# A change to a kernel

A Trainium2 kernel in Tile. Each change is traced through the code before it is run; then its result is given, and at the end why.

## The inputs

From the reference program:

~~~python
D_MODEL = 1024
BATCH = 1
SEQ = 256
DEPTH = 1
HEAD_DIM = 64
MOBA_HEADS = 8
FOX_HEADS = 8
A_WIDTH = MOBA_HEADS * HEAD_DIM
B_WIDTH = FOX_HEADS * HEAD_DIM
ROPE_DIM = HEAD_DIM // 4
ROPE_THETA = 500000.0
MOBA_BLOCK = 256
MOBA_TOPK = 3
MOBA_Q_CHUNK = 64
Q_BLOCK = 128
FORGET_BIAS_CENTER = 3.0
PEER_HEADS = 8
PEER_NKEYS = 128
PEER_NEXPERTS = PEER_NKEYS * PEER_NKEYS
PEER_KEY_DIM = 256
PEER_HALF = PEER_KEY_DIM // 2
PEER_TOPK = 16
PEER_TOKEN_CHUNK = 128
IN_COLS = 3 * A_WIDTH + 3 * B_WIDTH + FOX_HEADS + 2 * D_MODEL
RMS_EPS = 1e-6
DEPTH_2 = 2
CHUNK = 64
N_META = 16
N_A = DEPTH_2 // 2
N_B = DEPTH_2 - N_A
D_FF = 2816
POOL_WINDOWS = (2, 4, 8, 16)
N_POOL_GROUPS = len(POOL_WINDOWS)
POOL_GROUP = D_MODEL // N_POOL_GROUPS
N_HEADS = 8
QK_NOPE = 64
QK_ROPE = 32
V_HEAD = 64
KV_RANK = 256
Q_RANK = 384
ROPE_THETA_2 = 10000.0
EPS = 1e-6
_drawn_inputs = setup_inputs
def setup_inputs(seed=0):
    out = dict(first_inputs(seed))
    for name, value in second_inputs(seed + 1).items():
        if name != "x":
            out[name + "_2"] = value
    return out
def setup_inputs(seed=0):
    import zlib
    import numpy as np
    out = dict(_drawn_inputs(seed))
    spreads = {}
    factors = {'norm_mix_g': 2.83,
     'kv_in_norm_2': 3.988,
     'kv_latent_norm_2': 4.242,
     'q_latent_norm_2': 5.737}
    for name, (base, spread) in spreads.items():
        noise = np.random.default_rng([zlib.crc32(name.encode()), seed]).standard_normal(out[name].shape)
        drawn = base * np.exp(spread * noise) if base else spread * noise
        out[name] = __import__('jax').numpy.asarray(drawn.astype(out[name].dtype))
    for name, factor in factors.items():
        out[name] = (out[name] * factor).astype(out[name].dtype)
    return out
~~~

## The kernel

This version passes the check below. Parts that the changes do not touch are left out, as marked.

~~~python
import math
from contextlib import ExitStack
import concourse.bass as bass
import concourse.tile as tile
from concourse import mybir
from concourse._compat import with_exitstack
F32 = mybir.dt.float32
F32R = mybir.dt.float32r
BF = mybir.dt.bfloat16
U32 = mybir.dt.uint32
AF = mybir.ActivationFunctionType
OP = mybir.AluOpType
AX = mybir.AxisListType
PSUM = bass.MemoryType.PSUM
D = 1024
C8 = 8
T1 = 256
META = 16
T2 = T1 + META
FF = 2816
NF = FF // 128
EPS = 1e-6
NEG = -1.0e30
LOW = -3.0e38
NK = 128
TOPK = 16
ROUTE_US = 1.25
GATE_RATE = 0.95
WARM = 27
NS0 = 24
MORE = 3
PAIRS = [(a, b) for a in range(16) for b in range(16) if (a + 1) * (b + 1) <= 16]
NPAIR = len(PAIRS)
GAINS = ["mix", "ffn", "fin", "f1_0", "m_0", "f2_0", "kvin", "f1_1", "m_1", "f2_1", "final", "pscale"]
GOFF = {n: 8 * i for i, n in enumerate(GAINS)}
GOFF["kvl"] = 8 * len(GAINS)
GOFF["ql"] = GOFF["kvl"] + 2
GOFF["bf"] = GOFF["ql"] + 3
NGAIN = GOFF["bf"] + 8
CST = {}
NCST = []
for _g in ((("ident", 128), ("ones", 128), ("iota", 128)),
           (("rot1", 128), ("cos1", 256), ("sin1", 256), ("tri", 256), ("mask1", 128)),
# ... lines 44 to 50 left out
UNITS = {}
_o = 0
for _n, _w in (("qa", 4), ("ka", 4), ("va", 4), ("qb", 4), ("kb", 4), ("vb", 4), ("ga", 8), ("gb", 8),
               ("ba", 4), ("bb", 4), ("wo1", 8), ("pq", 16), ("u", 128), ("v", 128),
               ("f1gu_0", 44), ("f1d_0", 22), ("pool", 2), ("f2gu_0", 44), ("f2d_0", 22),
               ("dkv", 3), ("f1gu_1", 44), ("f1d_1", 22), ("dq", 3), ("uk", 1), ("uq", 2), ("uv", 1), ("uq2", 1), ("wo2", 4),
               ("f2gu_1", 44), ("f2d_1", 22)):
    UNITS[_n] = _o
    _o += _w
NUNITS = _o
class Stream:
    def __init__(self, nc, pool, src, n, raws, ahead):
        self.nc, self.src, self.n = nc, src, n
        self.pool, self.raws = pool, raws
        self.rings = [[pool, "w", ahead, ahead]]
        self.raw, self.hi, self.parts, self.ring = {}, {}, {}, {}
        self.nl = self.nh = self.nv = 0
        self.lag = 1
    def load(self):
        if self.nl < self.n:
            t = self.pool.tile([128, 8, 128], F32, name="raw", bufs=self.raws)
            self.nc.sync.dma_start(t, self.src[self.nl].rearrange("p (c m) -> p c m", c=8))
            self.raw[self.nl] = t
            self.nl += 1
    def grow(self, pool, more):
        self.rings.append([pool, "x", more, more])
    def coarse(self):
        if self.nh < self.n:
            r = max(self.rings, key=lambda r: r[3])
            r[3] -= 1
            hi = r[0].tile([128, 8, 128], F32R, name=r[1] + "hi", bufs=r[2])
            self.nc.scalar.activation(hi, self.raw[self.nh], AF.Copy)
            self.hi[self.nh] = hi
            self.ring[self.nh] = r
            self.nh += 1
    def fine(self):
        if self.nv < self.n:
            r, hi, ring = self.raw.pop(self.nv), self.hi.pop(self.nv), self.ring[self.nv]
            lo = ring[0].tile([128, 8, 128], F32R, name=ring[1] + "lo", bufs=ring[2])
            self.nc.vector.tensor_sub(lo, r, hi.bitcast(F32))
            self.parts[self.nv] = (hi, lo)
            self.nv += 1
            self.load()
    def catch_up(self, lag=0):
        self.lag = lag
        while self.nv < self.nh:
            self.fine()
    def take(self, u):
        return self.parts[u]
    def done(self, u):
        self.parts.pop(u)
        self.ring.pop(u)[3] += 1
        self.coarse()
        if self.nh - self.nv > self.lag or self.nh == self.n:
            self.fine()
@with_exitstack
def body(ctx: ExitStack, tc: tile.TileContext, wall, xT_in, meta_in, wf_in, sel_in, keys_in, gains_in, c0_in, c1_in, c2_in, c3_in, out):
    nc = tc.nc
    PE, ACT, DVE, POOL, SP = nc.tensor, nc.scalar, nc.vector, nc.gpsimd, nc.sync
    consts = ctx.enter_context(tc.tile_pool(name="consts", bufs=1))
    wpool = ctx.enter_context(tc.tile_pool(name="weights", bufs=1))
    mmp = ctx.enter_context(tc.tile_pool(name="mmp", bufs=2, space=PSUM))
    ctx.enter_context(tc.manual_schedule())
    gains = consts.tile([128, NGAIN], F32, name="gains")
    ctab = [consts.tile([128, NCST[0]], F32, name="c0"), None, None, None]
    W = Stream(nc, wpool, wall, NUNITS, 4, 3)
    def K(name):
        t, o, w = CST[name]
        return ctab[t][:, o:o + w]
    def G(name, c, n=1):
        o = GOFF[name] + c
        return gains[:, o:o + n]
    def mm(ps, a, b, first=True, last=True):
        PE.matmul(ps, a, b, start=first, stop=last, skip_group_check=True)
    def mm3(ps, w, x, first, last):
        mm(ps, w[0], x[0], first, False)
        mm(ps, w[0], x[1], False, False)
        mm(ps, w[1], x[0], False, last)
    waiting = []
    def flush():
        for f in waiting:
            f()
        waiting.clear()
    def split(hi, lo, src, wait=False):
        ACT.activation(hi, src, AF.Copy)
        f = lambda: DVE.tensor_sub(lo, src, hi.bitcast(F32))
        waiting.append(f) if wait else f()
    def split_gain(hi, lo, src, g, wait=False):
        ACT.activation(hi, src, AF.Copy, scale=g)
        f = lambda: DVE.scalar_tensor_tensor(lo, src, g, hi.bitcast(F32), op0=OP.mult, op1=OP.subtract)
        waiting.append(f) if wait else f()
    def psum():
        return mmp.tile([128, 512], F32, name="mm")
    ident = K("ident")
    ones = K("ones")
    hA = ctx.enter_context(tc.tile_pool(name="hA", bufs=1))
    xh = hA.tile([128, 8, T2], F32R, name="xh")
    xl = hA.tile([128, 8, T2], F32R, name="xl")
    hT = hA.tile([128, 8, T2], F32, name="hT")
    rB = hA.tile([128, T2], F32, name="rB")
    acc = hA.tile([128, T2], F32, name="acc")
    sqt = hA.tile([128, 2, T2], F32, name="sqt")
    rt = hA.tile([128, 12], F32, name="rt")
    rfin = hA.tile([128, 4], F32, name="rfin")
    def norm_chunk(c, n, h, parts):
        for hi, lo, g in parts:
            split_gain(hi, lo, h, g, wait=True)
        if c == 0:
            ACT.activation(acc[:, :n], h, AF.Square)
        else:
            ACT.activation(sqt[:, c % 2, :n], h, AF.Square)
        if c:
            waiting.append(lambda: DVE.tensor_add(acc[:, :n], acc[:, :n], sqt[:, c % 2, :n]))
    COLS = {T1: ((0, 128), (128, 128)), T2: ((META, 128), (META + 128, 128), (0, META))}
    def newton(r, v, width, by=None):
# ... lines 166 to 171 left out
        for _ in range(3):
            by.tensor_mul(t, r, r)
            by.tensor_mul(t, t, m)
            if by is DVE:
                by.scalar_tensor_tensor(r, t, 1.5, r, op0=OP.add, op1=OP.mult)
            else:
                by.tensor_scalar(t, t, 1.5, None, op0=OP.add)
                by.tensor_mul(r, r, t)
    def token_sums(p, n):
        flush()
        for k, (c, _) in enumerate(COLS[n]):
            mm(p[:, k:k + 1], acc[:, c:c + 128], ones[:, :1])
        return p[:, :len(COLS[n])]
    def inv_rms(p, n, width=D, by=None):
        newton(rt[:, :len(COLS[n])], token_sums(p, n), width, by)
    def spread(p, n, dst=None, mul=1.0):
        for k, (c, m) in enumerate(COLS[n]):
            mm(p[:, c:c + m], rt[:m, k:k + 1].to_broadcast([m, 128]), ident[:m, :m])
        ACT.activation(rB[:, :n] if dst is None else dst, p[:, :n], AF.Copy, scale=mul)
    b1 = ExitStack()
    sb = b1.enter_context(tc.tile_pool(name="b1", bufs=1))
    ps1 = b1.enter_context(tc.tile_pool(name="ps1", bufs=1, space=PSUM))
    ctab[1] = sb.tile([128, NCST[1]], F32, name="c1")
    sel = sb.tile([8, 1024], F32, name="sel")
    xT = sb.tile([128, 8, T1], F32, name="xT")
    wf = sb.tile([128, 8, 8], F32, name="wf")
    idle = sb.tile([128, 256], BF, name="idle")
    DVE.memset(idle, 0.0)
    ACT.activation(idle[:, :8], idle[:, 8:16], AF.Copy)
    ip = ps1.tile([128, 512], F32, name="a0")
# ... lines 202 to 206 left out
    POOL.dma_start(gains, gains_in)
    for _ in range(W.raws - 1):
        W.load()
    POOL.dma_start(ctab[0], c0_in)
# ... lines 211 to 213 left out
    zg = sb.tile([128, 16, T1], F32, name="zg")
    W.coarse()
    W.fine()
    for c in range(8):
        split_gain(xh[:, c, :T1], xl[:, c, :T1], xT[:, c], G("mix", c))
    for i in range(2):
        W.coarse()
        W.fine()
        ACT.activation(zg[:, 4 * i:4 * i + 4], xT[:, 4 * i:4 * i + 4], AF.Square)
    for n in (4, 2):
        DVE.tensor_add(zg[:, :n], zg[:, :n], zg[:, n:2 * n])
    DVE.tensor_add(acc[:, :T1], zg[:, 0], zg[:, 1])
    wfh, wfl = (sb.tile([128, 8, 8], F32R, name=f"wf{i}") for i in range(2))
    identb = sb.tile([128, 128], BF, name="identb")
    maskb = sb.tile([128, 128], BF, name="maskb")
    cosq = sb.tile([128, T1], F32, name="cosq")
    sinq = sb.tile([128, T1], F32, name="sinq")
    cosk = sb.tile([128, T1], F32, name="cosk")
    sink = sb.tile([128, T1], F32, name="sink")
    r8 = sb.tile([128, T1], F32, name="r8")
    def scratch1():
        return ps1.tile([128, 512], F32, name="pt", bufs=2)
    def stats1():
        spread(scratch1(), T1)
        DVE.scalar_tensor_tensor(cosq, K("cos1"), 0.125, rB[:, :T1], op0=OP.mult, op1=OP.mult)
        DVE.scalar_tensor_tensor(sinq, K("sin1"), 0.125, rB[:, :T1], op0=OP.mult, op1=OP.mult)
    def stats1_rest():
        DVE.tensor_mul(cosk, K("cos1"), rB[:, :T1])
        DVE.tensor_mul(sink, K("sin1"), rB[:, :T1])
        DVE.tensor_scalar(r8, rB[:, :T1], 0.125, None, op0=OP.mult)
        DVE.tensor_copy(rtok, rt[:, 0:2])
        split(wfh, wfl, wf)
        DVE.tensor_copy(identb, ident)
        DVE.tensor_copy(maskb, K("mask1"))
    rtok = sb.tile([128, 2], F32, name="rtok")
    def products(ps, u, n, X, chunks=range(8)):
        w = W.take(u)
        for c in chunks:
            mm3(ps[:, :n], (w[0][:, c], w[1][:, c]), (X[0][:, c, :n], X[1][:, c, :n]), c == 0, c == 7)
    def tile_T(u, evac, n=T1, X=(xh, xl), between=None):
        ps = psum()
        products(ps, u, n, X)
        if between:
            between()
        evac(ps)
        W.done(u)
    qA = sb.tile([128, 4, T1], F32, name="qA")
    kA = sb.tile([128, 4, T1], F32, name="kA")
    qB = sb.tile([128, 4, T1], F32, name="qB")
    kB = sb.tile([128, 4, T1], F32, name="kB")
    vA = sb.tile([128, 2, 512], F32, name="vA")
    vB = sb.tile([128, 2, 512], F32, name="vB")
    late = []
    def run_late(n=8):
        for f in late[:n]:
            f()
        del late[:n]
    def rope_evac(dst, j, cos, sin):
        def f(ps):
            raw = sb.tile([128, T1], F32, name="rraw", bufs=5)
            ACT.activation(raw, ps[:, :T1], AF.Copy)
            DVE.tensor_mul(dst[:, j], ps[:, :T1], cos)
            def g():
                rp = scratch1()
                mm(rp[:, :T1], K("rot1"), raw)
                t = sb.tile([128, T1], F32, name="rsin", bufs=2)
                DVE.tensor_mul(t, rp[:, :T1], sin)
                DVE.tensor_add(dst[:, j], dst[:, j], t)
            late.append(g)
        return f
    def v_units(name, dst):
        ps = [ps1.tile([128, 512], F32, name=f"y{t}") if name == "va" else psum() for t in range(2)]
# ... lines 286 to 300 left out
    cN = sb.tile([8, T1], F32, name="cN")
    def forget():
# ... lines 303 to 305 left out
        f = sb.tile([8, T1], F32, name="fT")
# ... lines 307 to 311 left out
        z, e, w, s, a, lf = (sb.tile([128, 2, 8], F32, name=f"f{i}") for i in range(6))
# ... lines 313 to 334 left out
    def attention1(q, k, v, dst, decay):
        y = [ps1.tile([128, 512], F32, name=f"y{t}") for t in range(2)]
        den = sb.tile([128, 2, 8], F32, name="den", bufs=2)
        Ps, PTs = {}, {}
        def scores(j):
            P = sb.tile([128, 2, 384], F32, name="P", bufs=2)
            nm = sb.tile([128, 4], F32, name="nm", bufs=2)
            a = [ps1.tile([128, 512], F32, name=f"a{i}") for i in range(2)]
# ... lines 343 to 363 left out
        def transposes(j):
            P = Ps.pop(j)
            PT = sb.tile([128, 2, 384], F32, name="PT", bufs=2)
            for i in range(2):
                pt = scratch1()
                for b in range(3):
                    PE.transpose(pt[:, b * 128:(b + 1) * 128], P[:, i, b * 128:(b + 1) * 128], ident)
                if i:
                    DVE.tensor_copy(PT[:, i], pt[:, :384])
                else:
                    ACT.activation(PT[:, i], pt[:, :384], AF.Copy)
            PTs[j] = PT
        def values(j):
            PT = PTs.pop(j)
            for i in range(2):
                h = 2 * j + i
                hs = slice(64 * h, 64 * h + 64)
                mm(y[0][:, hs], PT[:, i, :128], v[:, 0, hs])
                mm(y[1][:, hs], PT[:, i, 128:256], v[:, 0, hs], True, False)
                mm(y[1][:, hs], PT[:, i, 256:384], v[:, 1, hs], False, True)
# ... lines 384 to 392 left out
        yn = sb.tile([128, 2, 512], F32, name="yn")
        for t in range(2):
            DVE.tensor_mul(yn[:, t].rearrange("p (h d) -> p h d", h=8), y[t].rearrange("p (h d) -> p h d", h=8),
                           den[:, t][:, :, None].to_broadcast([128, 8, 64]))
        yield
        for t in range(2):
            pt = scratch1()
            for c in range(4):
                PE.transpose(pt[:, c * 128:(c + 1) * 128], yn[:, t, c * 128:(c + 1) * 128], ident)
            split(dst[0][:, :, t * 128:(t + 1) * 128], dst[1][:, :, t * 128:(t + 1) * 128],
                  pt.rearrange("p (c q) -> p c q", c=4))
    yA = [sb.tile([128, 4, T1], F32R, name=f"yA{i}") for i in range(2)]
    yB = [sb.tile([128, 4, T1], F32R, name=f"yB{i}") for i in range(2)]
    def step(g):
        return next(g, None)
    def scaled(dst, mul):
        def f(ps):
            DVE.tensor_mul(dst, ps[:, :T1], mul[:, :T1])
        return f
    first = [psum(), psum()] + [ps1.tile([128, 512], F32, name=n) for n in ("y0", "y1", "a1")]
    for j, ps in enumerate(first):
        products(ps, UNITS["qa"] + j, T1, (xh, xl))
        W.done(UNITS["qa"] + j)
        if j == 2:
# ... lines 417 to 427 left out
    for _ in v_units("va", vA):
        run_late(2)
    aA = attention1(qA, kA, vA, yA, False)
    fg = forget()
    for j in range(4):
# ... lines 433 to 435 left out
    for j in range(4):
        tile_T(UNITS["kb"] + j, scaled(kB[:, j], rB))
        step(aA)
    for _ in v_units("vb", vB):
        step(aA)
    aB = attention1(qB, kB, vB, yB, True)
    def sigmoid(i):
        ACT.activation(zg[:, 2 * i:2 * i + 2], zg[:, 2 * i:2 * i + 2], AF.Sigmoid)
    for j in range(16):
        tile_T(UNITS["ga"] + j, scaled(zg[:, j], rB))
        step(aB)
        if j >= 6 and j % 2 == 0:
            sigmoid(j // 2 - 3)
    for i in range(5, 8):
        sigmoid(i)
    mg = sb.tile([128, 8, T1], F32, name="mg")
    mh = sb.tile([128, 8, T1], F32R, name="mh")
    ml = sb.tile([128, 8, T1], F32R, name="ml")
    for br, (name, ysrc) in enumerate((("ba", yA), ("bb", yB))):
        for u in range(4):
            w = W.take(UNITS[name] + u)
            for d2 in range(2):
                d = 2 * u + d2
                ps = ps1.tile([128, 512], F32, name=f"a{d // 2 % 2}") if d % 2 else psum()
                for c in range(4):
                    mm3(ps[:, :T1], (w[0][:, 4 * d2 + c], w[1][:, 4 * d2 + c]), (ysrc[0][:, c], ysrc[1][:, c]),
                        c == 0, c == 3)
                if br == 0:
                    DVE.tensor_mul(mg[:, d], ps[:, :T1], zg[:, d])
                else:
                    t = sb.tile([128, T1], F32, name="mgt", bufs=2)
# ... lines 467 to 470 left out
                    del waiting[:-1]
                    split(mh[:, d], ml[:, d], mg[:, d], wait=True)
            W.done(UNITS[name] + u)
    flush()
    def residual1(d):
        def f(ps):
            DVE.tensor_add(hT[:, d, :T1], ps[:, :T1], xT[:, d])
            flush()
            norm_chunk(d, T1, hT[:, d, :T1], [(xh[:, d, :T1], xl[:, d, :T1], G("ffn", d))])
            if d == 7:
                flush()
        return f
    for d in range(8):
        tile_T(UNITS["wo1"] + d, residual1(d), X=(mh, ml))
    b1.close()
    p1 = ExitStack()
    pe = p1.enter_context(tc.tile_pool(name="pe", bufs=1))
    psa = p1.enter_context(tc.tile_pool(name="psa", bufs=1, space=PSUM))
    psg = p1.enter_context(tc.tile_pool(name="psg", bufs=2, space=PSUM))
    s0 = ExitStack()
    S0 = s0.enter_context(tc.tile_pool(name="s0", bufs=1, side="right")).tile([128, NS0, T1], F32, name="S0")
    S = pe.tile([128, NK - NS0, T1], F32, name="S")
    def Sx(i):
        return S0[:, i] if i < NS0 else S[:, i - NS0]
    i1T = pe.tile([128, T1], F32, name="i1T")
    i2T = pe.tile([128, T1], F32, name="i2T")
    gT = pe.tile([128, T1], F32, name="gT")
    iota = K("iota")
    top = [(NK - NS0) * T1]
    def slots(words, dt=F32):
        top[0] -= words
        v = S.rearrange("p a b -> p (a b)")[:, top[0]:top[0] + words]
        return v if dt == F32 else v.bitcast(dt)
    def hk(v):
        return v.rearrange("p (h k) -> p h k", h=8)
    keys = slots(2048).rearrange("p (j n) -> p j n", j=16)
# ... lines 507 to 533 left out
    def bc(ap, shape):
        return ap.to_broadcast([128] + shape)
# ... lines 536 to 554 left out
    def route_exp():
        for t in range(2):
            ACT.activation(fa[t], fa[t], AF.Exp)
        yield 0.1
    def route_third(t):
# ... lines 560 to 584 left out
        tp = psg.tile([128, 512], F32, name="g")
        for n, src in enumerate((i1[t], i2[t], bv[t])):
            PE.transpose(tp[:, n * 128:(n + 1) * 128], src.rearrange("p h k -> p (h k)"), ident)
        for n, dst in enumerate((i1T, i2T, gT)):
            ACT.activation(dst[:, t * 128:(t + 1) * 128], tp[:, n * 128:(n + 1) * 128], AF.Copy)
        yield 0.1
    def scores(j):
        if j % 4 == 0:
            scores.ps = [psg.tile([128, 512], F32, name="g") for _ in range(2)]
        for t in range(2):
            mm(scores.ps[t][:, (j % 4) * 128:(j % 4 + 1) * 128], qhT[j % 4][:, t * 128:(t + 1) * 128], keys[:, j])
        if j % 4 == 3:
            for t in range(2):
                ACT.activation(sc[t][:, j - 3:j + 1], scores.ps[t].rearrange("p (j n) -> p j n", j=4), AF.Copy)
    tasks = []
    def pump(budget):
        spent = 0.0
        while spent < budget and tasks:
            c = next(tasks[0], None)
            if c is None:
                tasks.pop(0)
            else:
                spent += c
        return spent
    def gtile():
        return psg.tile([128, 512], F32, name="g")
    def q_evac(j):
        def f(ps):
            DVE.tensor_mul(qhT[j % 4], ps[:, :T1], rB[:, :T1])
        return f
    first = [psum(), psum()] + [psa.tile([128, 512], F32, name=f"po0{s}") for s in range(2)]
    for j, ps in enumerate(first):
        products(ps, UNITS["pq"] + j, T1, (xh, xl))
        if j < 2:
            W.done(UNITS["pq"] + j)
# ... lines 620 to 627 left out
    for j in range(4, 16):
        tile_T(UNITS["pq"] + j, q_evac(j), between=lambda: [scores(i) for i in range(0 if j == 4 else j - 1, j)])
        if j < 12:
            DVE.scalar_tensor_tensor(xn[:, j - 4], hT[:, j - 4, :T1], G("ffn", j - 4), rB[:, :T1], op0=OP.mult,
                                     op1=OP.mult)
        if j % 4 == 0:
# ... lines 634 to 636 left out
    for c in range(8):
        split(xh[:, c, :T1], xl[:, c, :T1], xn[:, c])
    scores(15)
    po = [[psa.tile([128, 512], F32, name=f"po{t}{s}") for s in range(2)] for t in range(2)]
# ... lines 641 to 645 left out
    OHB = [v4(scr[:, n * 512:(n + 1) * 512]) for n in range(2)]
    OHG = [v4(scr[:, 1024 + n * 512:1024 + (n + 1) * 512]) for n in range(2)]
    OHA = [v4(sqt[:, n, :256].bitcast(BF)) for n in range(2)]
    NQ = T1 // 4
    built = 0
    def onehot(q):
        t = slice(4 * q, 4 * q + 4)
        DVE.tensor_tensor(OHA[q % 2], bc(iota[:, None, :], [4, 128]), bc(i1T[:, t, None], [4, 128]), op=OP.is_equal)
        for i in range(4):
            ACT.activation(OHG[q % 2][:, i], OHA[q % 2][:, i], AF.Copy, scale=gT[:, 4 * q + i:4 * q + i + 1])
        DVE.tensor_tensor(OHB[q % 2], bc(iota[:, None, :], [4, 128]), bc(i2T[:, t, None], [4, 128]), op=OP.is_equal)
    def gate_mm(q):
        g = psg.tile([128, 512], F32, name="g")
        for i in range(4):
            mm(g[:, i * 128:(i + 1) * 128], OHB[q % 2][:, i], OHG[q % 2][:, i])
        return g
    def gate_out(q, g):
        nonlocal built
        gv = g.rearrange("p (t n) -> p n t", t=4)
        t = slice(4 * q, 4 * q + 4)
        n = nexp
        DVE.tensor_mul(S0[:, :, t], gv[:, :NS0], S0[:, :, t])
        DVE.tensor_mul(S[:, :n - NS0, t], gv[:, NS0:n], S[:, :n - NS0, t])
        if n < NK:
            ACT.activation(S[:, n - NS0:, t], gv[:, n:], AF.Copy)
        built = 4 * q + 4
    def expert_mm(i):
        ps = psum()
        products(ps, UNITS["u"] + i, T1, (xh, xl))
        return ps
    def expert_out(i, ps):
        if built < T1:
            ACT.activation(Sx(i)[:, built:], ps[:, built:T1], AF.Gelu)
        if built:
            hv = pe.tile([128, T1], F32, name="hv", bufs=2)
            ACT.activation(hv[:, :built], ps[:, :built], AF.Gelu)
        W.done(UNITS["u"] + i)
        if built:
            DVE.tensor_mul(Sx(i)[:, :built], hv[:, :built], Sx(i)[:, :built])
    AH = [xh[:, 5 + n, :T1] for n in range(3)]
    AL = [xl[:, 5 + n, :T1] for n in range(3)]
    A0 = pe.tile([128, 2, T1], F32R, name="A0")
    def gated(k):
        return (A0[:, 0], A0[:, 1]) if k == 0 else (AH[k % 3], AL[k % 3])
    def asplit(k):
        if k < NK:
            split(*gated(k), Sx(k))
    tasks += [route_first(range(12, 14)), route_first(range(14, 16)), route_second(0), route_second(1), route_exp(),
              route_third(0), route_third(1)]
    nexp, debt = 0, 0.0
    while tasks:
        assert nexp < nfree
        expert_out(nexp, expert_mm(nexp))
# ... lines 699 to 736 left out
    VU = UNITS["v"]
    def values(k, t, sides=(0, 1)):
        w = W.take(VU + k)
        wv = [[w[i].rearrange("p a b -> p (a b)")[:, s * 512:(s + 1) * 512] for s in range(2)] for i in range(2)]
        ah, al = (a[:, t * 128:(t + 1) * 128] for a in gated(k))
        for s in sides:
            mm(po[t][s], ah, wv[0][s], False, False)
            mm(po[t][s], ah, wv[1][s], False, False)
        for s in sides:
            mm(po[t][s], al, wv[0][s], False, k == NK - 1)
    LAST = (NK - 2, NK - 1)
    for k in range(LAST[0]):
# ... lines 749 to 752 left out
        if k == NS0:
            s0.close()
            W.grow(ctx.enter_context(tc.tile_pool(name="xw", bufs=1, side="right", reuse_waits="tile")), MORE)
# ... lines 756 to 761 left out
    rx = pe.tile([128, 8], F32, name="rx")
    SP.dma_start(hT[:, :, :META], meta_in)
    def turn(t, s):
        p = gtile() if t else psum()
        for c in range(4):
            PE.transpose(p[:, c * 128:(c + 1) * 128], hn[t][:, (4 * s + c) * 128:(4 * s + c + 1) * 128], ident)
        return p
    def to_features(p, t, s):
        for c in range(4):
            d = 4 * s + c
            dst = hT[:, d, META + 128 * t:META + 128 * t + 128]
            if t or s:
                DVE.tensor_scalar(dst, p[:, c * 128:(c + 1) * 128], G("fin", d), None, op0=OP.mult)
            else:
                ACT.activation(dst, p[:, c * 128:(c + 1) * 128], AF.Copy, scale=G("fin", d))
            if t:
                flush()
                norm_chunk(d, T2, hT[:, d], [(xh[:, d], xl[:, d], G("f1_0", d))])
    def square(t):
        ACT.activation(junk, hn[t], AF.Square, accum_out=rx[:, t:t + 1])
# ... lines 782 to 808 left out
    W.grow(ctx.enter_context(tc.tile_pool(name="xw2", bufs=1, side="right", reuse_waits="tile")), 1)
    pm = ExitStack()
    mp = pm.enter_context(tc.tile_pool(name="mp", bufs=1, side="right"))
    ctab[3] = mp.tile([128, NCST[3]], F32, name="c3")
    ACT.dma_start(ctab[3], c3_in)
    def ffn(gu, down, nxt, pf, n, h, r, sums=None, scales=None, inserts=None, feed=None):
        pf, fw = pf
        sums = sums or (lambda: inv_rms(pf.tile([128, 512], F32, name="st"), n))
        scales = scales or (lambda: spread(pf.tile([128, 512], F32, name="st"), n))
        gh = fw.tile([128, NF, T2], F32R, name="gh")
        gl = fw.tile([128, NF, T2], F32R, name="gl")
        def half(u, ps, chunks=range(8)):
            products(ps, u, n, (xh, xl), chunks)
        def pair():
            return psum(), pf.tile([128, 512], F32, name="up", bufs=2)
        def gate_evac(gp):
            t1 = fw.tile([128, T2], F32, name="t1", bufs=2)
            DVE.tensor_mul(t1[:, :n], gp[:, :n], r)
            ACT.activation(t1[:, :n], t1[:, :n], AF.Silu)
            return t1
        def up_evac(up):
            t2 = fw.tile([128, T2], F32, name="t2", bufs=2)
            DVE.tensor_mul(t2[:, :n], up[:, :n], r)
            return t2
        def join(j, t1, t2):
            DVE.tensor_mul(t2[:, :n], t1[:, :n], t2[:, :n])
            split(gh[:, j, :n], gl[:, j, :n], t2[:, :n], wait=True)
        def evac(pairs):
            ts = [(j, gate_evac(gp), up_evac(up)) for j, (gp, up) in pairs]
            for t in ts:
                join(*t)
        a, b = pair(), pair()
        if feed:
            W.catch_up()
            for c in range(8):
                feed(c)
                tiles = [(W.take(gu[j] + i), ps[i]) for j, ps in ((0, a), (1, b)) for i in range(2)]
                for w, ps in tiles:
                    mm(ps[:, :n], w[0][:, c], xh[:, c, :n], c == 0, False)
                    mm(ps[:, :n], w[1][:, c], xh[:, c, :n], False, False)
                for w, ps in tiles:
                    mm(ps[:, :n], w[0][:, c], xl[:, c, :n], False, c == 7)
            sums()
            W.done(gu[0])
            c = [pf.tile([128, 512], F32, name="kv", bufs=2) for _ in range(2)]
# ... lines 854 to 865 left out
            W.done(gu[2] + 1)
        else:
            half(gu[0], a[0], range(7))
            half(gu[0] + 1, a[1], range(7))
# ... lines 870 to 880 left out
        flush()
        for j in range(3 if feed else 2, NF):
            gp, up = pair()
            half(gu[j], gp)
# ... lines 885 to 893 left out
        for d in range(8):
            ps = psum()
            for c in range(NF):
                k = d * NF + c
                w = W.take(down + k // 8)
                mm3(ps[:, :n], (w[0][:, k % 8], w[1][:, k % 8]), (gh[:, c, :n], gl[:, c, :n]), c == 0, c == NF - 1)
                if k % 8 == 7:
                    W.done(down + k // 8)
# ... lines 902 to 905 left out
    def gu_units(name):
        return [UNITS[name] + 2 * j for j in range(NF)]
    def ffn_psum():
        s = ExitStack()
        p = s.enter_context(tc.tile_pool(name="pf", bufs=1, space=PSUM, reuse_waits="tile"))
        return s, p, (p, s.enter_context(tc.tile_pool(name="fw", bufs=1)))
    hX = hT[:, :, META:]
    def parts(name):
        return lambda d: norm_chunk(d, T2, hT[:, d], [(xh[:, d], xl[:, d], G(name, d))])
    def parts_x(name):
        return lambda d: norm_chunk(d, T1, hX[:, d], [(xh[:, d, :T1], xl[:, d, :T1], G(name, d))])
    def sums_only(n, h):
        return lambda d: norm_chunk(d, n, h[:, d], [])
    stk, pf, fp = ffn_psum()
    def sums0():
        v = token_sums(pf.tile([128, 512], F32, name="st"), T2)
        DVE.memset(rfin[:, 2:3], 1.0)
        ss = fp[1].tile([128, 4], F32, name="ss")
        DVE.tensor_mul(ss[:, :3], v, rfin[:, 0:3])
        DVE.tensor_mul(ss[:, :3], ss[:, :3], rfin[:, 0:3])
        newton(rt[:, 0:3], ss[:, :3], D)
        DVE.tensor_mul(rt[:, 0:3], rt[:, 0:3], rfin[:, 0:3])
    def scales0():
        spread(pf.tile([128, 512], F32, name="st"), T2)
        DVE.tensor_copy(rt[:, 0:3], rfin[:, 0:3])
        rF = fp[1].tile([128, T2], F32, name="rF")
        late.append(lambda: spread(pf.tile([128, 512], F32, name="st"), T2, dst=rF))
        for c in range(8):
            late.append(lambda c=c: DVE.tensor_mul(hT[:, c], hT[:, c], rF))
    def residual0():
        while late:
            late.pop(0)()
            yield
        W.coarse()
        W.fine()
    ffn(gu_units("f1gu_0"), UNITS["f1d_0"], parts("m_0"), fp, T2, hT, rB, sums0, scales0, residual0(), lambda c: None)
    z = mp.tile([128, 3, D], F32, name="z")
    W.catch_up()
    TS = (slice(META, META + 128), slice(META + 128, T2), slice(0, 128))
    BW = ((META, 144), (META + 128, 128), (0, 2 * META))
    band = K("band").rearrange("p (w n) -> p w n", w=4)
    def zmm(ps, u, t):
        w = W.take(UNITS["pool"] + u)
        for g in range(2):
            for c in range(2):
                k = 2 * (2 * u + g) + c
                wv = [w[i][:, 4 * g + 2 * c:4 * g + 2 * c + 2].rearrange("p a b -> p (a b)") for i in range(2)]
                dst = ps[:, 256 * g:256 * g + 256]
                mm(dst, xh[:, k, TS[t]], wv[0], c == 0 and g == 0, False)
                mm(dst, xh[:, k, TS[t]], wv[1], False, False)
                mm(dst, xl[:, k, TS[t]], wv[0], False, c == 1)
    def zout(ps, u, t):
        dst = z[:, t, 512 * u:512 * u + 512]
        if t % 2:
            DVE.tensor_copy(dst, ps)
        else:
            ACT.activation(dst, ps, AF.Copy)
    zb = [psum, lambda: pf.tile([128, 512], F32, name="up", bufs=2)]
    for n in range(6):
# ... lines 965 to 967 left out
        if n == 2:
            W.done(UNITS["pool"])
        if n == 1:
            inv_rms(pf.tile([128, 512], F32, name="st"), T2)
# ... lines 972 to 976 left out
    def pooled(d):
        if d > 7:
            flush()
            return
        ps = pf.tile([128, 512], F32, name="kv", bufs=2)
        o = 0
        for t, (t0, n) in enumerate(BW):
            mm(ps[:, t0:t0 + n], z[:, t, d * 128:(d + 1) * 128], band[:, d // 2, o:o + n], t == 0, t == 2)
            o += n
        DVE.scalar_tensor_tensor(hT[:, d], ps[:, :T2], G("pscale", d), hT[:, d], op0=OP.mult, op1=OP.add)
        flush()
        pn(d)
    def feed_pooled(c):
        if c == 0:
            pooled(0)
            pooled(1)
        pooled(c + 2)
        if c == 6:
            W.done(UNITS["pool"] + 1)
    def parts_kv(d):
        norm_chunk(d, T2, hT[:, d], [(xk[0][:, d], xk[1][:, d], G("kvin", d))])
        split_gain(xh[:, d, :T1], xl[:, d, :T1], hX[:, d], G("f1_1", d), wait=True)
    kv = []
    def next_parts(d):
        if d == 0:
            pm.close()
            kv.append(ctx.enter_context(tc.tile_pool(name="b2", bufs=1, side="right")))
            xk.extend(kv[0].tile([128, 8, T2], F32R, name=f"xk{i}") for i in range(2))
            ctab[2] = kv[0].tile([128, NCST[2]], F32, name="c2")
            SP.dma_start(ctab[2], c2_in)
        parts_kv(d)
    xk = []
    ffn(gu_units("f2gu_0"), UNITS["f2d_0"], next_parts, fp, T2, hT, rB, feed=feed_pooled)
    b2 = kv[0]
    kst = b2.tile([128, 8, T2], F32, name="kst")
    kr = b2.tile([128, T2], F32, name="kr")
    vv = b2.tile([128, 2, 512], F32, name="vv")
    ck = b2.tile([128, 3, T2], F32, name="ck")
    rK = b2.tile([128, T2], F32, name="rK")
    rx = b2.tile([128, 4], F32, name="rx2")
    ss = b2.tile([128, 4], F32, name="ss2")
    kh = [b2.tile([128, 2, 384], F32R, name=f"kh{i}") for i in range(2)]
    def second_norm(p, n, width, by):
        k = len(COLS[n])
        v = token_sums(p, n)
        DVE.tensor_mul(ss[:, :k], v, rx[:, :k])
        DVE.tensor_mul(ss[:, :k], ss[:, :k], rx[:, :k])
        newton(rt[:, :k], ss[:, :k], width, by)
        by.tensor_mul(rt[:, :k], rt[:, :k], rx[:, :k])
    def stt():
        return pf.tile([128, 512], F32, name="st")
    def kv_first():
        p = [pf.tile([128, 512], F32, name="kv", bufs=2) for _ in range(2)] + [psum()]
        for j in range(3):
            products(p[j], UNITS["dkv"] + j, T2, xk, range(7))
        inv_rms(stt(), T2)
        DVE.tensor_copy(rx[:, :3], rt[:, :3])
        for j in range(3):
            products(p[j], UNITS["dkv"] + j, T2, xk, [7])
        ACT.activation(ck[:, 2], p[2][:, :T2], AF.Copy)
        for j in range(2):
            DVE.tensor_copy(ck[:, j], p[j][:, :T2])
            norm_chunk(j, T2, ck[:, j], [])
        for j in range(3):
            W.done(UNITS["dkv"] + j)
        flush()
        zeros = sqt[:, :, :384 - T2]
        DVE.memset(zeros, 0.0)
        for k in kh:
            DVE.tensor_copy(k[:, :, T2:], zeros)
    def kv_rest():
        p = pf.tile([128, 512], F32, name="kv", bufs=2)
        mm(p[:, :T2], K("rot2"), ck[:, 2])
        t = b2.tile([128, T2], F32, name="rt2")
        DVE.tensor_mul(t, p[:, :T2], K("sin2"))
        DVE.tensor_mul(kr, ck[:, 2], K("cos2"))
        DVE.tensor_add(kr, kr, t)
        DVE.tensor_mul(kr, kr, rB)
        second_norm(stt(), T2, 256, POOL)
        yield
        yield
        spread(stt(), T2, rK)
        for j in range(2):
            DVE.scalar_tensor_tensor(ck[:, j], ck[:, j], G("kvl", j), rK, op0=OP.mult, op1=OP.mult)
            split(kh[0][:, j, :T2], kh[1][:, j, :T2], ck[:, j])
        yield
        DVE.tensor_copy(kst[64:, 0::2], kr[64:, None, :].to_broadcast([64, 4, T2]))
        yield
        DVE.tensor_copy(kst[:64, 1::2], kr[:64, None, :].to_broadcast([64, 4, T2]))
    kv_first()
    ffn(gu_units("f1gu_1"), UNITS["f1d_1"], parts_x("m_1"), fp, T1, hX, rB[:, META:], lambda: None,
        lambda: spread(stt(), T2), kv_rest())
    stk.close()
    stk = ExitStack()
    pq = stk.enter_context(tc.tile_pool(name="pq", bufs=1, space=PSUM, reuse_waits="tile"))
    ma = stk.enter_context(tc.tile_pool(name="ma", bufs=1))
    identb = ma.tile([128, 128], BF, name="identb2")
    maskb = ma.tile([128, 64], BF, name="maskb2")
    DVE.tensor_copy(identb, ident)
    DVE.tensor_copy(maskb, K("mask2"))
    cqp = [ma.tile([128, 3, T1], F32R, name=f"cqp{i}") for i in range(2)]
    qs = ma.tile([128, 8, T1], F32, name="qs")
    tQ = ma.tile([128, 2, T1], F32, name="tQ")
    rQ = ma.tile([128, T1], F32, name="rQ")
    rX = rB[:, :T1]
    def bank(tag):
        return pq.tile([128, 512], F32, name=tag, bufs=2)
    ve = ma.tile([32, 2, 512], F32, name="ve")
    POOL.memset(ve[:, 0], 0.0)
    W.catch_up()
    cps = [psum(), psum(), bank("pt")]
    for j in range(3):
        products(cps[j], UNITS["dq"] + j, T1, (xh, xl), range(7))
    ACT.activation(rx[:, 3:4], rB[:, 0:1], AF.Exp)
    inv_rms(bank("s"), T1, by=POOL)
    POOL.tensor_copy(rx[:, :2], rt[:, :2])
    for j in range(3):
        products(cps[j], UNITS["dq"] + j, T1, (xh, xl), [7])
    for j in range(3):
        norm_chunk(j, T1, cps[j][:, :T1], [(cqp[0][:, j], cqp[1][:, j], G("ql", j))])
        flush()
    W.done(UNITS["dq"])
    w = W.take(UNITS["uk"])
    for j in range(4):
        p = bank("sy"[j % 2])
        for c in range(2):
            mm3(p[:, :T2], (w[0][:, 2 * j + c], w[1][:, 2 * j + c]), (kh[0][:, c, :T2], kh[1][:, c, :T2]), c == 0, c == 1)
        ACT.activation(kst[:64, 2 * j], p[:64, :T2], AF.Copy)
        DVE.tensor_copy(kst[64:, 2 * j + 1], p[64:, :T2])
    qps = []
    def q_out(j):
        DVE.tensor_mul(qs[:, 2 * j:2 * j + 2], qps[j].rearrange("p (i q) -> p i q", i=2), tQ)
    def uq_mm(h):
        if h % 2 == 0:
            qps.append(psum())
        for c in range(3):
            n = 3 * h + c
            w = W.take(UNITS["uq"] + n // 8 if n < 16 else UNITS["uq2"])
            mm3(qps[h // 2][:, 256 * (h % 2):256 * (h % 2) + 256], (w[0][:, n % 8], w[1][:, n % 8]),
                (cqp[0][:, c], cqp[1][:, c]), c == 0 and h % 2 == 0, c == 2)
    def uv_tile(t):
        w = W.take(UNITS["uv"])
        p = bank("sy"[t % 2])
        for c in range(2):
            wv = [w[i][:, 4 * c:4 * c + 4].rearrange("p a b -> p (a b)") for i in range(2)]
            sl = slice(t * 128, (t + 1) * 128) if t < 2 else slice(240, 368)
            mm(p, kh[0][:, c, sl], wv[0], c == 0, False)
            mm(p, kh[0][:, c, sl], wv[1], False, False)
            mm(p, kh[1][:, c, sl], wv[0], False, c == 1)
        if t < 2:
            ACT.activation(vv[:, t], p, AF.Copy)
        if t == 1:
            DVE.tensor_copy(ve[:META, 0], p[:META])
# ... lines 1130 to 1138 left out
    uv_tile(0)
    spread(bank("pt"), T1, rQ, 1.0 / math.sqrt(96.0))
    DVE.tensor_mul(tQ, K("tq").rearrange("p (i q) -> p i q", i=2), rQ[:, None, :].to_broadcast([128, 2, T1]))
    q_out(0)
    uv_tile(1)
    uv_tile(2)
    q_out(1)
    NKEY = (144, T2)
    den = ma.tile([128, 8, 2], F32, name="den3")
    yp = [ma.tile([128, 4, T1], F32R, name=f"yp{i}") for i in range(2)]
    Pm, PTm, Ym, Nm = {}, {}, {}, {}
    def mla_scores(h):
        s = bank("s")
        dst = (s[:, :144], s[:, 144:416])
        q = [qs[:, h, t * 128:(t + 1) * 128] for t in range(2)]
        mm(dst[0], q[0], kst[:, h, :144], True, False)
        mm(s[:, 144:160], q[1], kst[:, h, 256:], False, False)
        mm(s[:, 160:416], q[1], kst[:, h, :256], False, False)
        for o, n in ((80, 64), (144, 16), (368, 48)):
            mm(s[:, o:o + n], identb, maskb[:, :n], False, o == 368)
        P = ma.tile([128, 416], F32, name="P2", bufs=3)
        nm = ma.tile([128, 2], F32, name="nm2", bufs=3)
        for t in range(2):
            DVE.tensor_reduce(nm[:, t:t + 1], dst[t], axis=AX.X, op=OP.max, negate=True)
        for t in range(2):
            ACT.activation(P[:, 144 * t:144 * t + NKEY[t]], dst[t], AF.Exp, bias=nm[:, t:t + 1],
                           accum_out=den[:, h, t:t + 1])
        Pm[h] = P
    def mla_transposes(h):
        P = Pm.pop(h)
        a = bank("pt")
        PT = ma.tile([128, 512], F32, name="PT2", bufs=2)
        PE.transpose(a[:, 0:128], P[:, 0:128], ident)
        PE.transpose(a[:, 128:256], P[:, 160:288], ident)
        PE.transpose(a[:, 256:384], P[:, 288:416], ident)
        PE.transpose(a[:32, 384:512], P[:, 128:160], ident)
        ACT.activation(PT[:, :384], a[:, :384], AF.Copy)
        DVE.tensor_copy(PT[:32, 384:], a[:32, 384:])
        PTm[h] = PT
    def mla_values(h):
        PT = PTm.pop(h)
# ... lines 1180 to 1182 left out
        hs = slice(64 * h, 64 * h + 64)
        mm(y[0], PT[:, :128], vv[:, 0, hs], True, False)
        mm(y[0], PT[:32, 384:], ve[:, 0, hs], False, True)
        mm(y[1], PT[:, 128:256], vv[:, 0, hs], True, False)
        mm(y[1], PT[:, 256:384], vv[:, 1, hs], False, False)
        mm(y[1], PT[:32, 384:], ve[:, 1, hs], False, True)
        if h % 2:
            c = h // 2
            yn = ma.tile([128, 2, 2, 64], F32, name="yn2", bufs=2)
            rd = ma.tile([128, 2, 2], F32, name="rd", bufs=2)
# ... lines 1193 to 1196 left out
    def mla_out(c):
        yn = Nm.pop(c)
        p = bank("pt")
        for t in range(2):
            PE.transpose(p[:, t * 128:(t + 1) * 128], yn[:, t].rearrange("p i d -> p (i d)"), ident)
        split(yp[0][:, c], yp[1][:, c], p[:, :T1])
    pn = parts_x("f2_1")
    wps = {}
    def wo_mm(d, chunks):
        if d not in wps:
            wps[d] = psum() if d % 4 < 2 else bank("s")
        for c in chunks:
            n = 4 * d + c
            w = W.take(UNITS["wo2"] + n // 8)
            mm3(wps[d][:, :T1], (w[0][:, n % 8], w[1][:, n % 8]), (yp[0][:, c], yp[1][:, c]), c == 0, c == 3)
    over = [UNITS["dq"] + 2, UNITS["uk"], UNITS["uq"], UNITS["uq"] + 1, UNITS["uv"], UNITS["uq2"]]
    W.lag = 1
# ... lines 1214 to 1237 left out
    for d in range(8):
        wo_mm(d, [3] if d < 4 else range(4))
        DVE.tensor_add(hX[:, d], hX[:, d], wps[d][:, :T1])
        flush()
# ... lines 1242 to 1248 left out
    def last(d):
        norm_chunk(d, T1, hX[:, d], [])
        ACT.activation(hX[:, d], hX[:, d], AF.Copy, scale=G("final", d))
# ... lines 1252 to 1309 left out
    def blocks(w, outer="m"):
        w = np.asarray(w)
        a = w.reshape(w.shape[0] // 128, 128, w.shape[1] // 128, 128)
        a = a.transpose((2, 0, 1, 3) if outer == "m" else (0, 2, 1, 3)).reshape(-1, 128, 128)
        if a.shape[0] % 8:
            a = np.concatenate([a, np.zeros((-a.shape[0] % 8, 128, 128), a.dtype)])
        return a.reshape(-1, 8, 128, 128).transpose(0, 2, 1, 3).reshape(-1, 128, 1024)
    def pair(a, b):
        a, b = blocks(a), blocks(b)
        return np.stack([a, b], axis=1).reshape(-1, 128, 1024)
# ... lines 1320 to 1325 left out
    qa, ka, va, qb, kb, vb, wf, ga, gb = cols
# ... lines 1327 to 1353 left out
    def cols8(g):
        g = np.asarray(g)
        return g.reshape(-1, 128).T
# ... lines 1357 to 1371 left out
def kernel(**inputs):
# ... lines 1373 to 1379 left out
    args = [nc.dram_tensor(k, a.shape, _mybir.dt.from_np(a.dtype), kind="ExternalInput").ap() for k, a in arrays.items()]
    args.append(nc.dram_tensor("out_0_dram", (128, 8, T1), F32, kind="ExternalOutput").ap())
# ... lines 1382 to 1387 left out
~~~

## The check

Each version is built for the chip and then run in the instruction-level simulator with its race detector on. The run must end, and the outputs must be finite and agree with the reference within bounds. A version can fail by a data race, a semaphore race, a deadlock, NaN or inf, wrong values, a read of memory that it has not written, or a refusal by the build. The simulator fills memory that was never written with NaN and refuses most reads of bytes that still belong to an earlier tile. Tile gives a tile its slot at its first write; tiles of one tag take their slots in the order in which the code first writes them, while other ready work may be reordered; a deadlock over slots is found when the kernel is built.

## Change 1, to the kernel above

~~~diff
--- before.py
+++ after.py
@@ -31,6 +31,11 @@
 MORE = 3
 PAIRS = [(a, b) for a in range(16) for b in range(16) if (a + 1) * (b + 1) <= 16]
 NPAIR = len(PAIRS)
+ALIGN = 256
+XROW = 320
+GROW = 288
+def moving(pool, name, chunks, n, row):
+    return pool.tile([128, chunks, row], F32R, name=name, align_bytes=ALIGN)[:, :, :n]
 GAINS = ["mix", "ffn", "fin", "f1_0", "m_0", "f2_0", "kvin", "f1_1", "m_1", "f2_1", "final", "pscale"]
 GOFF = {n: 8 * i for i, n in enumerate(GAINS)}
 GOFF["kvl"] = 8 * len(GAINS)
@@ -68,7 +73,7 @@
         self.lag = 1
     def load(self):
         if self.nl < self.n:
-            t = self.pool.tile([128, 8, 128], F32, name="raw", bufs=self.raws)
+            t = self.pool.tile([128, 8, 128], F32, name="raw", bufs=self.raws, align_bytes=ALIGN)
             self.nc.sync.dma_start(t, self.src[self.nl].rearrange("p (c m) -> p c m", c=8))
             self.raw[self.nl] = t
             self.nl += 1
@@ -78,7 +83,7 @@
         if self.nh < self.n:
             r = max(self.rings, key=lambda r: r[3])
             r[3] -= 1
-            hi = r[0].tile([128, 8, 128], F32R, name=r[1] + "hi", bufs=r[2])
+            hi = r[0].tile([128, 8, 128], F32R, name=r[1] + "hi", bufs=r[2], align_bytes=ALIGN)
             self.nc.scalar.activation(hi, self.raw[self.nh], AF.Copy)
             self.hi[self.nh] = hi
             self.ring[self.nh] = r
@@ -86,7 +91,7 @@
     def fine(self):
         if self.nv < self.n:
             r, hi, ring = self.raw.pop(self.nv), self.hi.pop(self.nv), self.ring[self.nv]
-            lo = ring[0].tile([128, 8, 128], F32R, name=ring[1] + "lo", bufs=ring[2])
+            lo = ring[0].tile([128, 8, 128], F32R, name=ring[1] + "lo", bufs=ring[2], align_bytes=ALIGN)
             self.nc.vector.tensor_sub(lo, r, hi.bitcast(F32))
             self.parts[self.nv] = (hi, lo)
             self.nv += 1
@@ -144,8 +149,7 @@
     ident = K("ident")
     ones = K("ones")
     hA = ctx.enter_context(tc.tile_pool(name="hA", bufs=1))
-    xh = hA.tile([128, 8, T2], F32R, name="xh")
-    xl = hA.tile([128, 8, T2], F32R, name="xl")
+    xh, xl = (moving(hA, n, 8, T2, XROW) for n in ("xh", "xl"))
     hT = hA.tile([128, 8, T2], F32, name="hT")
     rB = hA.tile([128, T2], F32, name="rB")
     acc = hA.tile([128, T2], F32, name="acc")
@@ -401,8 +405,8 @@
                 PE.transpose(pt[:, c * 128:(c + 1) * 128], yn[:, t, c * 128:(c + 1) * 128], ident)
             split(dst[0][:, :, t * 128:(t + 1) * 128], dst[1][:, :, t * 128:(t + 1) * 128],
                   pt.rearrange("p (c q) -> p c q", c=4))
-    yA = [sb.tile([128, 4, T1], F32R, name=f"yA{i}") for i in range(2)]
-    yB = [sb.tile([128, 4, T1], F32R, name=f"yB{i}") for i in range(2)]
+    yA = [moving(sb, f"yA{i}", 4, T1, T1) for i in range(2)]
+    yB = [moving(sb, f"yB{i}", 4, T1, T1) for i in range(2)]
     def step(g):
         return next(g, None)
     def scaled(dst, mul):
@@ -449,8 +453,7 @@
     for i in range(5, 8):
         sigmoid(i)
     mg = sb.tile([128, 8, T1], F32, name="mg")
-    mh = sb.tile([128, 8, T1], F32R, name="mh")
-    ml = sb.tile([128, 8, T1], F32R, name="ml")
+    mh, ml = (moving(sb, n, 8, T1, T1) for n in ("mh", "ml"))
     for br, (name, ysrc) in enumerate((("ba", yA), ("bb", yB))):
         for u in range(4):
             w = W.take(UNITS[name] + u)
@@ -492,9 +495,8 @@
     S = pe.tile([128, NK - NS0, T1], F32, name="S")
     def Sx(i):
         return S0[:, i] if i < NS0 else S[:, i - NS0]
-    i1T = pe.tile([128, T1], F32, name="i1T")
-    i2T = pe.tile([128, T1], F32, name="i2T")
-    gT = pe.tile([128, T1], F32, name="gT")
+    i1T = pe.tile([128, T1], F32, name="i1T", align_bytes=ALIGN)
+    i2T, gT = rB[:, :T1], acc[:, :T1]
     iota = K("iota")
     top = [(NK - NS0) * T1]
     def slots(words, dt=F32):
@@ -684,9 +686,9 @@
             DVE.tensor_mul(Sx(i)[:, :built], hv[:, :built], Sx(i)[:, :built])
     AH = [xh[:, 5 + n, :T1] for n in range(3)]
     AL = [xl[:, 5 + n, :T1] for n in range(3)]
-    A0 = pe.tile([128, 2, T1], F32R, name="A0")
+    A0 = [i1T.bitcast(F32R), i2T.bitcast(F32R)]
     def gated(k):
-        return (A0[:, 0], A0[:, 1]) if k == 0 else (AH[k % 3], AL[k % 3])
+        return A0 if k == 0 else (AH[k % 3], AL[k % 3])
     def asplit(k):
         if k < NK:
             split(*gated(k), Sx(k))
@@ -815,8 +817,7 @@
         pf, fw = pf
         sums = sums or (lambda: inv_rms(pf.tile([128, 512], F32, name="st"), n))
         scales = scales or (lambda: spread(pf.tile([128, 512], F32, name="st"), n))
-        gh = fw.tile([128, NF, T2], F32R, name="gh")
-        gl = fw.tile([128, NF, T2], F32R, name="gl")
+        gh, gl = (moving(fw, n_, NF, T2, GROW) for n_ in ("gh", "gl"))
         def half(u, ps, chunks=range(8)):
             products(ps, u, n, (xh, xl), chunks)
         def pair():
@@ -1001,7 +1002,7 @@
         if d == 0:
             pm.close()
             kv.append(ctx.enter_context(tc.tile_pool(name="b2", bufs=1, side="right")))
-            xk.extend(kv[0].tile([128, 8, T2], F32R, name=f"xk{i}") for i in range(2))
+            xk.extend(moving(kv[0], f"xk{i}", 8, T2, GROW) for i in range(2))
             ctab[2] = kv[0].tile([128, NCST[2]], F32, name="c2")
             SP.dma_start(ctab[2], c2_in)
         parts_kv(d)
@@ -1015,7 +1016,7 @@
     rK = b2.tile([128, T2], F32, name="rK")
     rx = b2.tile([128, 4], F32, name="rx2")
     ss = b2.tile([128, 4], F32, name="ss2")
-    kh = [b2.tile([128, 2, 384], F32R, name=f"kh{i}") for i in range(2)]
+    kh = [moving(b2, f"kh{i}", 2, 384, 384) for i in range(2)]
     def second_norm(p, n, width, by):
         k = len(COLS[n])
         v = token_sums(p, n)
@@ -1074,7 +1075,7 @@
     maskb = ma.tile([128, 64], BF, name="maskb2")
     DVE.tensor_copy(identb, ident)
     DVE.tensor_copy(maskb, K("mask2"))
-    cqp = [ma.tile([128, 3, T1], F32R, name=f"cqp{i}") for i in range(2)]
+    cqp = [moving(ma, f"cqp{i}", 3, T1, T1) for i in range(2)]
     qs = ma.tile([128, 8, T1], F32, name="qs")
     tQ = ma.tile([128, 2, T1], F32, name="tQ")
     rQ = ma.tile([128, T1], F32, name="rQ")
@@ -1145,7 +1146,7 @@
     q_out(1)
     NKEY = (144, T2)
     den = ma.tile([128, 8, 2], F32, name="den3")
-    yp = [ma.tile([128, 4, T1], F32R, name=f"yp{i}") for i in range(2)]
+    yp = [moving(ma, f"yp{i}", 4, T1, T1) for i in range(2)]
     Pm, PTm, Ym, Nm = {}, {}, {}, {}
     def mla_scores(h):
         s = bank("s")
~~~

### Trace

1. The diff, hunk by hunk.
 - Constants: `ALIGN = 256`, `XROW = 320`, `GROW = 288`. The helper `moving` allocates a F32R tile with rows of `row` words and returns `[:, :, :n]`.
 - Stream: the raw, hi and lo tiles get `align_bytes`. Tags and bufs are unchanged.
 - hA: xh and xl go from 8 rows of 272 words to 8 rows of 320.
 - b1: yA, yB, mh and ml keep their sizes but become aligned.
 - pe: i1T is aligned. The i2T and gT tiles are dropped and become views of rB and acc.
 - A0: its tile is dropped. It becomes the list of i1T and i2T bitcast to F32R.
 - ffn: gh and gl go from 22 rows of 272 words to 22 rows of 288.
 - b2: xk goes from rows of 272 to rows of 288. kh keeps its 384 and is aligned.
 - ma: cqp and yp keep their sizes and are aligned.
 - No semaphore or PSUM bank is touched.

2. Are the strided views legal? `products` reads `X[0][:, c, :n]` with n = 256 or 272, which is contiguous inside one row of 320. `zmm` reads `xh[:, k, TS[t]]` up to column 272. In the down loop, `gh[:, c, :n]` for c = 0, 10 and 21 starts at words 0, 2880 and 6048 and ends by word 6320 of 6336. The words from n to `row` are never written, and the returned view excludes them, so no printed line reads them. `k[:, :, T2:]` on kh still covers 272 to 384, and `slice(240, 368)` stays inside it. Dim 0 still steps one row per partition. This closes.

3. Who writes i2T under its new name? `route_third(t)` writes `dst[:, t * 128:(t + 1) * 128]` by ACT into i1T, `rB[:, :T1]` and `acc[:, :T1]`. The last reads of rB as a scale are `q_evac(15)` and the xn products at j = 4 to 11. Both are issued before `tasks += [... route_third(0), route_third(1)]`. The ffn use of acc is the token sum behind the same rB. The write overlaps the bytes of those reads in the same tiles, so it waits for them. The route_* bodies are partly left out, and no printed line uses rB or acc in that interval.

4. Can A0 overwrite indices that are still needed? `asplit(0)` writes i1T and i2T from `Sx(0)`. Sx(0) is final only after `gate_out(q, g)` has multiplied `S0[:, :, t]` for q = 0, 1, ..., 63. Each gate_out needs its `onehot(q)`, which reads `i1T[:, t, None]` and `i2T[:, t, None]`. An asplit(0) on finished data therefore comes after onehot(63). The calling lines are left out. `gT` is not part of A0, and its last read is also in onehot(63).

5. Does anything rewrite A0 before `values(0, t)` reads it? rB is next written by `spread` in scales0 of the first ffn, after all values. acc is rewritten by `norm_chunk(d, T2, ...)` in to_features, after the gates. For k = 1, 2 and 3, gated picks AH[1], AH[2] and AH[0], which are chunks 6, 7 and 5 of xh at the new row length. ACT writes hi through a F32R view, and the subtraction reads the same bytes as F32. The Trainium skill does not say whether a tile with older F32 writers may feed a F32R matmul. This stays a small doubt.

6. Space in the expert phase, in bytes per partition.
 - consts: gains 109 words padded to 448, c0 1536, giving 1984.
 - weights: raw 4 × 4096 plus hi and lo 6 × 4096, giving 40960.
 - hA: xh and xl 2 × 10240, hT 8704, rB 1088, acc 1088, sqt 2176, rt 64, rfin 32, giving 33632.
 - S 106496, S0 24576, i1T 1024, hv 2048, rx 32.
 - The sum is 210752, against about 208 KiB. The Trainium skill's SBUF page gives about 208 KiB usable after the descriptor scratch.
 - The old printed sum was 211776, so the removed 4096 pay for the added 3072. Tiles in left-out lines were there before; the padding for alignment is not counted here. This phase likely closes.

7. Space in b1: the growth is 3072 and nothing is removed. The b1 tiles printed sum to about 133440: zg 16384, q/k 16384, v 8192, yA/yB 16384, mh/ml 16384, mg 8192, P and PT 12288, and the rest. With 1984 + 40960 + 33632 the total is about 210016. That is under about 212,800 by about 2,800, before tiles in left-out lines of forget and attention1. The total cannot be fully formed, so it stays open.

8. Space with fw and b2 both open. `next_parts(0)` closes pm and opens b2 on the right. `stk`, which holds fw, closes only after the f1gu_1 ffn. xw and xw2 belong to ctx and stay open.
 - consts + weights + hA: 1984 + 40960 + 33632 = 76576.
 - xw: `MORE` = 3, hi and lo, 24576. xw2: 8192. Running total 109344.
 - fw: gh and gl 2 × 22 × 288 × 4 = 50688, t1 and t2 4 × 1088 = 4352, rF 1088, ss 32, giving 56160. Running total 165504.
 - b2: xk 2 × 8 × 288 × 4 = 18432, kst 8704, kr 1088, vv 4096, ck 3264, rK 1088, rt2 1088, rx2 and ss2 64, kh 6144, giving 43968.
 - c2: its widths are in left-out lines, but the uses fix them. `K("rot2")` is 128, cos2 and sin2 are multiplied over T2 = 272 each, mask2 serves `maskb` [128, 64], and tq serves `[128, 2, T1]` = 512. c0 is printed whole, and c1 and c3 live in closed pools. That is 1248 words, 4992.
 - The sum is 165504 + 43968 + 4992 = 214464.

9. Does the same sum fit for the old code? The old version had xh/xl smaller by 3072, gh/gl by 2816 and xk by 1024, giving 207552, which is 5440 under 212992, the page's about 208 KiB. The change grows this phase by 6912 and removes nothing here, because the dropped i2T, gT and A0 lived in pe. 214464 exceeds 212992, the page's about 208 KiB, by 1472 even with no padding for alignment. Could something not coexist? kh, ck, kst and rK are written in kv_first and kv_rest, while `ffn(gu_units("f1gu_1"), ...)` uses gh, gl, t1 and t2 of the same fw. xk is its own tag in a bufs=1 pool, so its slots are not shared.

10. Remaining: cqp and yp in ma come after `stk.close()`, when 56160 bytes are free again, and they keep their sizes. The generator unpackings yield exactly two views each, and `split(*gated(0), ...)` accepts the list.

11. Weighing: the data flow of the aliases closes on the gate_out-before-asplit dependence. The fault met first is space, where b2 opens beside fw with the widened rows and needs 214464 bytes against 212992, on every schedule. The residual doubt is the exact limit that the left-out lines of kernel set for the descriptor scratch. The forecast is that the build refuses for lack of SBUF.

Verdict before the run: the build refuses it (chance of passing: 30 in 100).

### Result

The version was refused by the build.

~~~text
ValueError: Not enough space for pool "b2" with 48.6875 kb per partition, max_allocated=0 in MemoryType.SB. There was 43.8125 kb per partition left
  Pool allocated at kernel.py:1004
  line 1384, in kernel: body(tc, *args)
~~~

## Trying a fix

Steps 8 and 9 found this. At line 1004 "b2" asks 48.6875 kb, 43.8125 kb is left: 4992 bytes short. A repair must find these without narrowing rows. `vv`, first written after fw closes, can live in ma; `rt2`, dead before `rK` is written, can share it.

~~~diff
--- before.py
+++ after.py
@@ -1012,5 +1012,4 @@
     kst = b2.tile([128, 8, T2], F32, name="kst")
     kr = b2.tile([128, T2], F32, name="kr")
-    vv = b2.tile([128, 2, 512], F32, name="vv")
     ck = b2.tile([128, 3, T2], F32, name="ck")
     rK = b2.tile([128, T2], F32, name="rK")
@@ -1049,5 +1048,5 @@
         p = pf.tile([128, 512], F32, name="kv", bufs=2)
         mm(p[:, :T2], K("rot2"), ck[:, 2])
-        t = b2.tile([128, T2], F32, name="rt2")
+        t = rK
         DVE.tensor_mul(t, p[:, :T2], K("sin2"))
         DVE.tensor_mul(kr, ck[:, 2], K("cos2"))
@@ -1084,4 +1083,5 @@
         return pq.tile([128, 512], F32, name=tag, bufs=2)
     ve = ma.tile([32, 2, 512], F32, name="ve")
+    vv = ma.tile([128, 2, 512], F32, name="vv")
     POOL.memset(ve[:, 0], 0.0)
     W.catch_up()
~~~

The b2 pool loses 4096 + 1088 = 5184 bytes and needs 44672 against 44864, a margin of 192 if padding stays equal. The printed ma tiles rise to about 45536, below the roughly 56160 that fw frees; left-out ma tiles are a risk. Sharing `rK` only adds a wait of ACT on DVE's earlier sum. The F32R views of i1T and rB in A0 have not yet been judged by a finished build, so a second fault may show. Chance of passing: 66 in 100.

The patched version was refused by the build.

~~~text
DOES NOT COMPILE: [INTERNAL_ERROR] [NCC_INLA001] Unhandled exception with message: === BIR verification failed ===
Reason: Instruction output is consumed by FP32r matmult I-8620 but is not rounded to FP32r
Instruction: I-4764
Opcode: Activation
Instruction Source: (Activation: I-4764)Source Kernel "kernel:"File "kernel.py",line 591
Output index: 0
Argument AP:
Access Pattern: [[256,128],[1,128]]
Offset: 0
Memory Location: {i1T_2491}@SB<0,200704>(128x1024)#Internal DebugInfo: <i1T_2491||[128, 256]>
[cut]
~~~

### A second try, on top of the first

The space fault is gone and another that it hid now shows. The verifier says that FP32r matmult I-8620 consumes {i1T_2491}, which the Activation at line 591 wrote unrounded: `route_third` writes indices through the F32 tile, and the change makes `A0` a F32R bitcast of it. The later ACT write in `split` does not clear the earlier writer. `i2T` repeats the slip: `spread` writes rB as F32. A repair needs operands whose every writer emits F32R. Indices compared with iota are integers, so rounding keeps them; the scales in rB cannot be rounded so. Hence `A0` becomes two F32R tiles that also hold i1T and i2T, written as F32R and read through F32 views. The rB space pays: it takes every second `hv`.

~~~diff
--- before.py
+++ after.py
@@ -496,6 +496,7 @@
     def Sx(i):
         return S0[:, i] if i < NS0 else S[:, i - NS0]
-    i1T = pe.tile([128, T1], F32, name="i1T", align_bytes=ALIGN)
-    i2T, gT = rB[:, :T1], acc[:, :T1]
+    A0 = [moving(pe, f"A0{i}", 1, T1, T1)[:, 0] for i in range(2)]
+    i1T, i2T = (a.bitcast(F32) for a in A0)
+    gT = acc[:, :T1]
     iota = K("iota")
     top = [(NK - NS0) * T1]
@@ -588,5 +589,5 @@
         for n, src in enumerate((i1[t], i2[t], bv[t])):
             PE.transpose(tp[:, n * 128:(n + 1) * 128], src.rearrange("p h k -> p (h k)"), ident)
-        for n, dst in enumerate((i1T, i2T, gT)):
+        for n, dst in enumerate((A0[0], A0[1], gT)):
             ACT.activation(dst[:, t * 128:(t + 1) * 128], tp[:, n * 128:(n + 1) * 128], AF.Copy)
         yield 0.1
@@ -680,5 +681,5 @@
             ACT.activation(Sx(i)[:, built:], ps[:, built:T1], AF.Gelu)
         if built:
-            hv = pe.tile([128, T1], F32, name="hv", bufs=2)
+            hv = rB[:, :T1] if i % 2 else pe.tile([128, T1], F32, name="hv")
             ACT.activation(hv[:, :built], ps[:, :built], AF.Gelu)
         W.done(UNITS["u"] + i)
@@ -687,5 +688,4 @@
     AH = [xh[:, 5 + n, :T1] for n in range(3)]
     AL = [xl[:, 5 + n, :T1] for n in range(3)]
-    A0 = [i1T.bitcast(F32R), i2T.bitcast(F32R)]
     def gated(k):
         return A0 if k == 0 else (AH[k % 3], AL[k % 3])
~~~

Both operands of expert 0 now have only F32R writers on printed lines, and rB never feeds a F32R matmul. The pe pool stays level apart from padding for alignment: one more 1024-byte tile, one `hv` slot less. In rB, `hv` is used only once `built` is above 0, after the routing, and waits are tracked by bytes. Risks are a left-out reader of rB or a left-out F32 writer of i1T, and values never yet compared in this version. Chance of passing: 77 in 100.

The patched version passed the check.

The pass confirms that `b2` fits and that the verifier accepts the FP32r operands; the patched version was not run on a chip. Both hunk groups cure their faults for the check and keep every widened row. The patch gives up `i2T` living in rB. `hv` keeps two buffers, one of them in rB; a single `hv` slot would also have paid. The exact 192-byte margin remains unproven. The first hunk group alone was run and was refused by the verifier; the second alone was not run, and it frees no bytes in the phase of `b2`.

## Why change 1 failed

Two rules decide. A pool must fit in the bytes left when it opens, and `next_parts(0)` opens `b2` while the pool of `gh` and `gl` is still held; before the change, narrower rows left room. The verifier's message gives the second: an output that the verifier counts as consumed by a FP32r matmult must be written rounded to FP32r. Here it counted the index write in `route_third`, although by the printed code `split` overwrites those bytes for expert 0. Before the change a separate F32R `A0` tile, written through `split`, kept the F32 index writes away from such operands.

On a chip. The build refuses this version, so no program exists and nothing reaches a chip.

The trace in hindsight. Steps 8 and 9 decided the first refusal, but their totals are too low. Step 8's `b2` total, 43968 + 4992 = 48960, is false: the message gives 49856. Its 165504 for the other pools is low as well: of about 212,800 bytes, the 44864 left mean about 168,000 taken. Step 11 is false in "needs 214464 bytes against 212992": the shortfall is 4992, not 1472, which stands only as a floor. Step 9's "5440 under" for the old code rests on the same totals. Step 8's "the uses fix them" for `c2` was an inference about a left-out table. Step 7's open total is settled: the build got past `b1`.

Step 5's "small doubt" was the second fault, and step 11's "data flow of the aliases closes" overlooked it: the F32 writers of `i1T` were enough for a refusal. The patched version ran with `gT` in acc and with `A0` over both index tiles; `i2T` in rB was never run.

To carry over. When a change widens rows for alignment, add up each phase in which the widened tiles coexist with other open pools; bytes saved in a pool of another phase do not count. Treat a total that leaves out the padding for alignment as a lower bound. When a F32 tile is reused as a F32R matmul operand, check each of its writers, not just the last one.
